# A change to a kernel

A Trainium2 kernel in raw Bass. Each change is traced through the code before it is run; then its result is given, and at the end why.

## The inputs

From the reference program:

~~~python
D_MODEL = 1024
BATCH = 1
SEQ = 256
DEPTH = 1
EPS = 1e-6
ROPE_THETA = 500000.0
Q_BLOCK = 128
MLA_HEADS = 8
MLA_Q_LORA = 256
MLA_KV_LORA = 128
MLA_NOPE = 64
MLA_ROPE = 32
MLA_V = 64
DSA_HEADS = 8
DSA_HEAD_DIM = 64
DSA_ROT = DSA_HEAD_DIM // 4
IDX_HEADS = 8
IDX_DIM = 64
IDX_ROT = IDX_DIM // 4
TOPK_MAX = 256
N_EXPERTS = 32
TOP_K = 4
D_FF = 1024
SWIGLU_LIMIT = 7.0
SWIGLU_ALPHA = 1.702
EXPERT_BLOCK = 256
IN_SPLITS = (MLA_Q_LORA, MLA_KV_LORA, MLA_ROPE,
             DSA_HEADS * DSA_HEAD_DIM, DSA_HEAD_DIM, DSA_HEAD_DIM,
             IDX_HEADS * IDX_DIM, IDX_DIM, IDX_HEADS,
             D_MODEL, D_MODEL)
D_IN = 256 + 128 + 32 + 512 + 64 + 64 + 512 + 64 + 8 + D_MODEL + D_MODEL
kernel_name = 'hybrid_mla_dsa_gated_moe_block'
_drawn_inputs = setup_inputs
def setup_inputs(seed: int = 0) -> dict:
    key = jax.random.key(seed)
    ks = jax.random.split(key, 20)
    f32 = jnp.float32
    L = DEPTH
    def nrm(k, shape, scale):
        return jax.random.normal(k, shape, f32) * scale
    def gain(k, shape):
        return 1.0 + 0.1 * jax.random.normal(k, shape, f32)
    return {
        'x': nrm(ks[0], (BATCH, SEQ, D_MODEL), 1.0),
        'positions': jnp.tile(jnp.arange(SEQ, dtype=jnp.int32)[None, :], (BATCH, 1)),
        'attn_norm_g': gain(ks[1], (L, D_MODEL)),
        'w_in': nrm(ks[2], (L, D_MODEL, D_IN), D_MODEL ** -0.5),
        'mla_q_norm_g': gain(ks[3], (L, MLA_Q_LORA)),
        'mla_w_uq': nrm(ks[4], (L, MLA_Q_LORA, MLA_HEADS * (MLA_NOPE + MLA_ROPE)), MLA_Q_LORA ** -0.5),
        'mla_kv_norm_g': gain(ks[5], (L, MLA_KV_LORA)),
        'mla_w_ukv': nrm(ks[6], (L, MLA_KV_LORA, MLA_HEADS * (MLA_NOPE + MLA_V)), MLA_KV_LORA ** -0.5),
        'w_branch_mla': nrm(ks[7], (L, MLA_HEADS * MLA_V, D_MODEL), (MLA_HEADS * MLA_V) ** -0.5),
        'w_branch_dsa': nrm(ks[8], (L, DSA_HEADS * DSA_HEAD_DIM, D_MODEL), (DSA_HEADS * DSA_HEAD_DIM) ** -0.5),
        'w_out': nrm(ks[9], (L, D_MODEL, D_MODEL), D_MODEL ** -0.5),
        'ffn_norm_g': gain(ks[10], (L, D_MODEL)),
        'router_w': nrm(ks[11], (L, D_MODEL, N_EXPERTS), D_MODEL ** -0.5),
        'router_b': nrm(ks[12], (L, N_EXPERTS), 0.01),
        'w_gate_up': nrm(ks[13], (L, N_EXPERTS, D_MODEL, 2 * D_FF), D_MODEL ** -0.5),
        'b_gate_up': nrm(ks[14], (L, N_EXPERTS, 2 * D_FF), 0.02),
        'w_down': nrm(ks[15], (L, N_EXPERTS, D_FF, D_MODEL), D_FF ** -0.5),
        'b_down': nrm(ks[16], (L, N_EXPERTS, D_MODEL), 0.02),
        'final_norm_g': gain(ks[17], (D_MODEL,)),
    }
def setup_inputs(seed=0):
    import zlib
    import numpy as np
    out = dict(_drawn_inputs(seed))
    spreads = {}
    factors = {'b_gate_up': 5.161, 'b_down': 5.973}
    for name, (base, spread) in spreads.items():
        noise = np.random.default_rng([zlib.crc32(name.encode()), seed]).standard_normal(out[name].shape)
        drawn = base * np.exp(spread * noise) if base else spread * noise
        out[name] = __import__('jax').numpy.asarray(drawn.astype(out[name].dtype))
    for name, factor in factors.items():
        out[name] = (out[name] * factor).astype(out[name].dtype)
    return out
~~~

## The kernel

This version passes the check below. Parts that the changes do not touch are left out, as marked.

~~~python
from contextlib import ExitStack
import numpy as np
import concourse.bass as bass
from concourse import mybir
ALU = mybir.AluOpType
ACT = mybir.ActivationFunctionType
AXX = mybir.AxisListType.X
F32 = mybir.dt.float32
F32R = mybir.dt.float32r
I32 = mybir.dt.int32
P = 128
TOKENS, D = 256, 1024
TT = TOKENS // P
EPS = 1e-6
# ... lines 15 to 19 left out
Q_LORA, KV_LORA, NOPE, ROPE, V_DIM = 256, 128, 64, 32, 64
QK = NOPE + ROPE
HD, ROT = 64, 16
# ... lines 23 to 29 left out
EXPERTS, EXP_K, FF = 32, 4, 1024
LIMIT, ALPHA = 7.0, 1.702
SLOTS = 64
CHUNKS = TOKENS // SLOTS
TABLE = EXPERTS * (CHUNKS + 1)
KC = D // P
BLK = 512
UNIT = KC * BLK
HALF = BLK // 2
RING = 6
FRONT_UNITS = 13
GU_UNITS, DN_UNITS = 4, 2
UNITS = GU_UNITS + DN_UNITS
SLOTS_W = 2 * UNITS
PARTS = {7: 2, 8: 2, 9: 4, 10: 4, 11: 4}
ORDER = (6, 7, 1, 8, 2, 3, 4, 9, 10, 5, 0, 11)
# ... lines 46 to 72 left out
def build(nc, x, positions, attn_norm_g, w_in, mla_q_norm_g, mla_w_uq, mla_kv_norm_g, mla_w_ukv,
# ... lines 74 to 77 left out
    with ctx:
        def sb(name, shape, dt=F32, scope=ctx):
            return scope.enter_context(nc.sbuf_tensor(name, shape, dt))
        def sem(name):
            return ctx.enter_context(nc.semaphore(name))
        cst = sb("cst", [P, KEPT])
        xs = sb("x_res", [P, TT, D])
        bias_gu = sb("bias_gu", [P, EXPERTS, 16])
        stat = sb("stat", [P, 16])
# ... lines 87 to 155 left out
        raw = sb("raw", [P, SLOTS_W, UNIT])
        gub = sb("gub", [P, 2, BLK])
        xT = sb("xT", [P, 4, 2, SLOTS])
        ev = sb("ev", [P, BLK])
# ... lines 160 to 164 left out
        scat = gated[:, :, :].rearrange("p t n -> p (t n)")
        final_g = raw[:, ORDER[0], 0:D]
        B = [ctx.enter_context(nc.psum_tensor(f"bank{i}", [P, BLK], F32)) for i in range(8)]
        ZB, TB, SB, VB = B[0:2], B[2:4], B[4:6], B[6:8]
        TURN = TB + SB
        IDX_BANKS = (SB, TB, SB)
        ACC, GU, PREP, DN = B[0:4], B[4:6], B[6], B[7]
        def const(name, rows=P):
# ... lines 173 to 188 left out
        part_in = {k: [sem(f"part_in{k}_{c}") for c in range(n - 1)] for k, n in PARTS.items()}
        raw_in = [sem(f"raw_in{i}") for i in range(SLOTS_W)]
        out_done = sem("out_done")
# ... lines 192 to 278 left out
        used = sem("used")
# ... lines 280 to 284 left out
        glu_ok = sem("glu_ok")
        lin_ok = sem("lin_ok")
        sig2_ok = sem("sig2_ok")
        prod_ok = sem("prod_ok")
        act_ok = sem("act_ok")
        dn_ev = sem("dn_ev")
        scat_ps = sem("scat_ps")
        sums_ok = sem("sums_ok")
        x1_in = sem("x1_in")
        yg_ok = sem("yg_ok")
        y_sq = sem("y_sq")
        y_ms = sem("y_ms")
# ... lines 297 to 303 stand in the diff
        w_uq_v = mla_w_uq[0].rearrange("(p c) n -> p c n", c=2)
        w_ukv_v = mla_w_ukv[0]
        w_br_v = [w[0].rearrange("(c p) n -> p c n", p=P) for w in (w_branch_mla, w_branch_dsa)]
# ... lines 307 to 312 stand in the diff
            return unit(n)[:, 0:KC * cols].rearrange("p (c n) -> p c n", c=KC)
        U_UP, U_G, U_BR, U_WO = 4, 5, 9, 11
        up_q = unit(U_UP)[:, 0:2 * HEADS * QK].rearrange("p (c n) -> p c n", c=2)
        up_kv = unit(U_UP)[:, 2 * HEADS * QK:2 * HEADS * QK + HEADS * (NOPE + V_DIM)]
        br_w = [unit(U_BR + i)[:, 0:4 * D].rearrange("p (c n) -> p c n", c=4) for i in range(2)]
        EXTRA = [16 if s in (1, U_UP % RING) else 0 for s in range(RING)]
        def landed_front(eng, n):
            eng.wait_ge(raw_in[n % RING], 16 * (n // RING + 1) + EXTRA[n % RING])
        def used_up(eng, n):
            if n < U_UP:
                eng.wait_ge(z_ps, 2 * n + 2)
# ... lines 324 to 327 left out
            elif n < U_WO:
                eng.wait_ge(br_ps, KC)
            else:
                eng.wait_ge(wo_ps, 3 + n - U_WO)
        FRONT_LOADS = [len([n for n in range(FRONT_UNITS) if n % RING == s]) for s in range(SLOTS_W)]
        def arrived(slot):
            return 16 * FRONT_LOADS[slot] + (EXTRA[slot] if slot < RING else 0)
        def landed_expert(eng, j, place):
            slot = ORDER[place % SLOTS_W]
            eng.wait_ge(raw_in[slot], 16 * j + (16 * (place // SLOTS_W + 1) + arrived(slot)))
            return raw[:, slot, :]
        def landed_part(eng, j, place, c):
            each = 4 // PARTS.get(place, 1)
            if c % each == 0 and c // each < PARTS.get(place, 1) - 1:
                eng.wait_ge(part_in[place][c // each], 16)
            elif c % each == 0:
                landed_expert(eng, j, place)
        def units_through_gate_up(i):
            if isinstance(i, int) and i == 0:
                return GU_UNITS
            return UNITS * i + (GU_UNITS - DN_UNITS)
        def units_through_down(i):
            return UNITS * i + (UNITS + GU_UNITS)
# ... lines 351 to 360 left out
        def _(sp):
            sp.dma_start(xs[:, 0, :], x[0, 0:P, :]).then_inc(x_in[0], 16)
            def load_front(n):
                if n >= RING:
                    used_up(sp, n - RING)
                done = raw_in[n % RING]
                if n == 0:
                    c0, w = Z_UNITS[0][0]
                    for cs, landed in zip(Z_FIRST, (*z_part, done)):
                        sp.dma_start(unit3(0, w)[:, cs, :], w_in_v[:, cs, c0:c0 + w]).then_inc(landed, 16)
                elif n == 1:
                    at = 0
                    for c0, w in Z_UNITS[1]:
                        sp.dma_start(unit3(1, 200)[:, :, at:at + w], w_in_v[:, :, c0:c0 + w]).then_inc(done, 16)
                        at += w
                elif n < 4:
                    c0, w = Z_UNITS[n][0]
                    sp.dma_start(unit3(n, w), w_in_v[:, :, c0:c0 + w]).then_inc(done, 16)
                elif n == U_UP:
                    sp.dma_start(up_kv, w_ukv_v).then_inc(done, 16)
                    sp.dma_start(up_q, w_uq_v).then_inc(done, 16)
                elif n < U_BR:
                    c0 = GATES_AT + (n - U_G) * BLK
                    sp.dma_start(unit3(n), w_in_v[:, :, c0:c0 + BLK]).then_inc(done, 16)
                elif n < U_WO:
                    sp.dma_start(br_w[n - U_BR], w_br_v[n - U_BR]).then_inc(done, 16)
                else:
                    c0 = (n - U_WO) * BLK
                    sp.dma_start(unit3(n), w_out_v[:, :, c0:c0 + BLK]).then_inc(done, 16)
            def load_gate_up(e, u, slot):
                sp.dma_start(raw[:, slot, :], w_gu_v[e, u // 2, :, u % 2 * UNIT:(u % 2 + 1) * UNIT]).then_inc(raw_in[slot], 16)
            def load_down(e, u, slot):
                sp.dma_start(raw[:, slot, :], w_dn_v[e, u]).then_inc(raw_in[slot], 16)
            load_front(0)
            sp.dma_start(xs[:, 1, :], x[0, P:2 * P, :]).then_inc(x_in[1], 16)
# ... lines 396 to 409 left out
            load_gate_up(0, 0, ORDER[0])
            sp.wait_ge(s_mx, 7)
            sp.wait_ge(pv_ps, 6)
            load_gate_up(0, 1, ORDER[1])
            used_up(sp, 7)
            load_gate_up(0, 2, ORDER[2])
            sp.wait_ge(s_mx, 12)
            load_gate_up(0, 3, ORDER[3])
            used_up(sp, 8)
            load_gate_up(1, 0, ORDER[4])
            sp.dma_start(rw[:, :, :], router_w[0].rearrange("(c p) n -> p c n", p=P)).then_inc(router_in, 16)
            for c in range(KC):
                sp.dma_start(g_ffn[:, c:c + 1], ffn_norm_g[0, c * P:(c + 1) * P].rearrange("(p a) -> p a", a=1)).then_inc(router_in, 16)
            used_up(sp, 9)
            load_gate_up(1, 1, ORDER[5])
            used_up(sp, 10)
            load_gate_up(1, 2, ORDER[6])
            load_gate_up(1, 3, ORDER[7])
            sp.wait_ge(br_ok, 2 * KC)
            load_down(0, 0, ORDER[8])
            used_up(sp, 11)
            load_down(0, 1, ORDER[9])
            used_up(sp, 12)
            load_gate_up(2, 0, ORDER[10])
            sp.wait_ge(lg_ps, 2)
            load_gate_up(2, 1, ORDER[11])
            def load_round(j, last):
                even = sp.snap((2 * j) % EXPERTS)
                odd = sp.snap((2 * j + 1) % EXPERTS)
                even_last = sp.snap((2 * j + (EXPERTS - 1)) % EXPERTS)
                even_next = sp.snap((2 * j + 2) % EXPERTS)
# ... lines 441 to 446 stand in the diff
                    for c in range(n):
                        at = slice(c * UNIT // n, (c + 1) * UNIT // n)
                        done = part_in[k][c] if c < n - 1 else raw_in[ORDER[k]]
                        sp.dma_start(raw[:, ORDER[k], at], src(at)).then_inc(done, 16)
                load(0, load_gate_up, even, 2)
                load(1, load_gate_up, even, 3)
                for u in range(DN_UNITS):
                    load(2 + u, load_down, even_last, u)
                if last:
                    for u in range(GU_UNITS):
# ... lines 457 to 464 stand in the diff
                    for u in range(DN_UNITS):
                        load(8 + u, load_down, even, u)
                    for u in range(DN_UNITS):
                        load(10 + u, load_gate_up, even_next, u)
            sp.wait_ge(n_ok, 1)
            pairs = sp.value_load(n_items[0:1, 1:2], min_val=EXPERTS // 2 - 2, max_val=EXPERTS * CHUNKS // 2 - 2) + 2
            with sp.Fori(1, pairs - 1) as j:
                load_round(j, False)
            load_round(pairs - 1, True)
            sp.wait_ge(used, SLOTS_W * pairs + (1 - SLOTS_W))
# ... lines 475 to 486 stand in the diff
            def gemm(o, lhs, rhs, n, start=True):
                for c in range(n):
                    mm = pe.matmul(o, lhs(c), rhs(c), start=start and c == 0, stop=c == n - 1)
                return mm
            def turned(o, src):
                return pe.transpose(o, src, ident)
            def open_clock(n):
                for _ in range(n):
                    pe.matmul(B[6][:, 0:P], work[:, 0, 0:P], work[:, 0, 0:P], start=True, stop=True)
            pe.wait_ge(warm_ok, 1)
            open_clock(5)
            pe.wait_ge(cst_in, 16)
            def turn_x(t):
                pe.wait_ge(x_in[t], 16)
                for c in range(KC):
                    tr = turned(B[2 + 2 * t + c // 4][:, (c % 4) * P:(c % 4 + 1) * P], xs[:, t, c:D:KC])
                    if c % 4 == 3:
                        tr.then_inc(hT_ps, 1)
            def spread_rstd():
                pe.wait_ge(diag_ok, TT)
                pe.wait_ge(rest_in, 16)
                for t in range(TT):
                    mm = pe.matmul(B[6][:, t * P:(t + 1) * P], const("ones"), diag[:, t, :], start=True, stop=True)
                mm.then_inc(rstd_ps, 1)
            z_n = 0
            def z_unit(n):
                nonlocal z_n
                w = sum(c for _, c in Z_UNITS[n])
                for t in range(TT):
# ... lines 516 to 523 left out
                    for c in range(KC):
# ... lines 525 to 532 left out
                        mm = pe.matmul(ZB[t][:, 0:w], hT[:, c, t * P:(t + 1) * P], unit3(n, w)[:, c, :],
                                       start=c == 0, stop=c == KC - 1)
                    mm.then_inc(z_ps, 1)
                    z_n += 1
            def scores(b):
                t, heads = BATCHES[b]
                w = P * (t + 1)
                for m, h in enumerate(heads):
                    mm = pe.matmul(SB[b % 2][:, m * w:(m + 1) * w], qmT[:, h, t * P:(t + 1) * P], kmT[:, h, 0:w],
                                   start=True, stop=True)
                mm.then_inc(s_ps, 1)
            def pair_scores(b, banks, signal):
                t = PAIR_BATCHES[b][0]
                w, n = P * (t + 1), len(PAIR_BATCHES[b][1])
                for m in range(n):
                    for k in range(2):
                        h = PAIR_BATCHES[b + k][1][m]
                        rows = slice(HD * k, HD * k + HD)
                        mm = pe.matmul(banks[k][:, m * w:(m + 1) * w], qT[rows, h // 2, t * P:(t + 1) * P], kT[rows, 0:w],
                                       start=True, stop=True)
                        if m == n - 1:
                            mm.then_inc(signal, 1)
# ... lines 555 to 565 left out
            def gate_block():
# ... lines 567 to 575 left out
                mm = gemm(ZB[g_n % 2][:, 0:TOKENS], lambda c: unit3(n)[:, c, a:a + P], lambda c: hT[:, c, :], KC)
                mm.then_inc(g_ps, 1)
# ... lines 578 to 619 left out
            for t in range(TT):
                at = slice(t * P, (t + 1) * P)
# ... lines 622 to 624 left out
                gemm(SB[1][:, 0:256], lambda c: c_qT[:, c, at], lambda c: up_q[:, c, BLK:768], 2).then_inc(up_ps, 1)
# ... lines 626 to 628 left out
                for j in range(2):
                    mm = gemm(VB[j][:, :], lambda c: c_kvT[:, at], lambda c: up_kv[:, j * BLK:(j + 1) * BLK], 1)
                mm.then_inc(up_ps, 1)
# ... lines 632 to 655 left out
            def turn_probs(b):
# ... lines 657 to 659 left out
                for m in range(4):
                    at = (m % 2) * 2 + m // 2 if b >= 8 else m
                    tr = turned(TB[b % 2][:, at * P:(at + 1) * P], prob[:, b % 2, m * P:(m + 1) * P])
                tr.then_inc(pT_ps, 1)
            def values(b):
                t, heads = BATCHES[b]
                pe.wait_ge(pT_ok, b + 1)
                for kt in range(t + 1):
                    for n, h in enumerate(heads):
                        m = n * (t + 1) + kt
                        half = V_DIM * (h % 2)
                        mm = pe.matmul(VB[t][half:half + V_DIM, (h // 2) * P:(h // 2 + 1) * P], v_ml[:, kt, h, :],
                                       probT[:, b % 2, m * P:(m + 1) * P], start=kt == 0, stop=kt == t)
                mm.then_inc(pv_ps, 1)
            def pair_values(b):
# ... lines 675 to 678 left out
                at = (heads[0] // 2) * P
                for kt in range(t + 1):
                    for k in range(2):
                        mm = pe.matmul(VB[t][V_DIM * k:V_DIM * (k + 1), at:at + n], z_kv[:, kt, HD:2 * HD],
                                       probT[:, (b + k) % 2, kt * n:(kt + 1) * n], start=kt == 0, stop=kt == t)
                        if kt == t:
                            mm.then_inc(pv_ps, 1)
# ... lines 686 to 721 left out
            def project(t, n, chunks=range(KC)):
                for c in chunks:
                    if t == 0 and n == 0:
                        pe.wait_ge(br_ok, 2 * (c + 1))
                    mm = pe.matmul(B[2 * t + n][:, :], mT[:, c, t * P:(t + 1) * P], unit3(U_WO + n)[:, c, :],
                                   start=c == 0, stop=c == KC - 1)
                if KC - 1 in chunks:
                    mm.then_inc(wo_ps, 1)
            def turn_x1(t, chunks, bank):
                pe.wait_ge(x1_ok, 2 * t + chunks[0] // 4 + 1)
# ... lines 732 to 734 left out
            def logits(t, chunks=range(KC)):
                for c in chunks:
                    mm = pe.matmul(B[t][:, 0:EXPERTS], x1T[:, c, t * P:(t + 1) * P], rw[:, c, :], start=c == 0, stop=c == KC - 1)
                if KC - 1 in chunks:
                    mm.then_inc(lg_ps, 1)
# ... lines 740 to 771 left out
            for t in range(TT):
                mm = pe.matmul(B[4][:, 0:EXPERTS], ones, sel[:, t, :], start=t == 0, stop=t == TT - 1)
            mm.then_inc(tot_ps, 1)
            def gather():
                for t in range(TT):
                    for half in range(2):
                        mm = pe.matmul(PREP[half * SLOTS:(half + 1) * SLOTS, :], onehot[:, t, :],
                                       xs[:, t, half * BLK:(half + 1) * BLK], start=t == 0, stop=t == TT - 1)
                mm.then_inc(gath_ps, 1)
            def turn_tokens(i):
                pe.wait_ge(gath_ev, i + 1)
                for c in range(4):
                    tr = turned(PREP[:, c * P:(c + 1) * P], ev[:, c:BLK:4])
# ... lines 785 to 795 left out
            pairs = pe.value_load(n_items[0:1, 1:2], min_val=EXPERTS // 2 - 2, max_val=EXPERTS * CHUNKS // 2 - 2) + 2
# ... lines 797 to 801 left out
            def scatter(i):
                pe.wait_ge(sc_ok, i + 1)
                pe.wait_ge(dn_ev, i + 1)
                for t in range(TT):
                    for half in range(2):
                        rows = slice(half * SLOTS, (half + 1) * SLOTS)
                        mm = pe.matmul(ACC[2 * t + half][:, :], scat[rows, t * P:(t + 1) * P], ev[rows, :],
                                       start=False, stop=True, skip_group_check=True)
                    mm.then_inc(scat_ps, 1)
            def start_sums():
                pe.wait_ge(gT_ok, 1)
                pe.wait_ge(bd_in, 16 * 5)
                for t in range(TT):
                    for n in range(2):
                        rows = slice((2 * t + n) * EXPERTS, (2 * t + n + 1) * EXPERTS)
                        mm = pe.matmul(ACC[2 * t + n][:, :], gateT[rows, t * P:(t + 1) * P], bd[rows, n * BLK:(n + 1) * BLK],
                                       start=True, stop=True)
                mm.then_inc(sums_ok, 1)
            def gate_up(j, odd, u, parted=False):
                i = 2 * j + odd
# ... lines 822 to 826 left out
                place = u if first else UNITS * odd - DN_UNITS + u
                w = raw[:, ORDER[place % SLOTS_W], :] if parted else landed_expert(pe, j, place)
                last = u == GU_UNITS - 1
                for k in range(2):
                    b, c = u // 2, 2 * (u % 2) + k
                    for pair in range(2):
                        if parted:
                            landed_part(pe, j, place, 2 * k + pair)
                        for half in range(2):
                            at = k * 2 * FF + pair * FF + half * BLK
                            mm = pe.matmul(GU[pair][half * SLOTS:(half + 1) * SLOTS, :], xT[:, c, b, :],
                                           w[:, at:at + BLK], start=u == 0 and k == 0, stop=last and k == 1)
                        if last and k == 1 and pair == 0:
                            mm.then_inc(glu_ps, 1)
                mm.then_inc(used, 1)
            def down(j, odd, u, parted=False, chunks=range(4)):
                i = 2 * j + odd
                pe.wait_ge(act_ok, i + 1)
                if u == 0 and (not isinstance(i, int) or i > 0):
                    pe.wait_ge(dn_ev, i)
                place = UNITS * odd + (UNITS + GU_UNITS - DN_UNITS) + u
                w = raw[:, ORDER[place % SLOTS_W], :] if parted else landed_expert(pe, j, place)
                for c in chunks:
                    if parted:
                        landed_part(pe, j, place, c)
                    for half in range(2):
                        at = c * D + half * BLK
                        mm = pe.matmul(DN[half * SLOTS:(half + 1) * SLOTS, :], actT[:, c, u, :], w[:, at:at + BLK],
# ... lines 855 to 887 stand in the diff
                    for c in range(4):
                        tr = turned(GU[pair][:, c * P:(c + 1) * P], ev_gu[:, pair, c:BLK:4])
                    tr.then_inc(turn_ps, 1)
            def next_tokens(i):
                pe.wait_ge(hot_ok, i + 2)
                if not isinstance(i, int) or i > 1:
                    pe.wait_ge(sc_ok, i - 1)
                gather()
            for u in range(GU_UNITS):
                gate_up(0, 0, u)
            next_tokens(0)
# ... lines 899 to 909 left out
            def item(j, odd):
                i = 2 * j + odd
                gate_up(j, odd, 0)
                turn_scatter(i - 2)
                gate_up(j, odd, 1)
                scatter(i - 2)
                gate_up(j, odd, 2)
                gate_up(j, odd, 3)
                next_tokens(i)
                down(j + (odd - 1), 1 - odd, 0)
                turn(i)
                turn_tokens(i + 1)
                down(j + (odd - 1), 1 - odd, 1)
            with pe.Fori(1, pairs - 1) as j:
                item(j, 0)
                item(j, 1)
            item(pairs - 1, 0)
            items = 2 * pairs
            gate_up(pairs - 1, 1, 0, True)
            turn_scatter(items - 3)
            gate_up(pairs - 1, 1, 1, True)
            scatter(items - 3)
            gate_up(pairs - 1, 1, 2, True)
            gate_up(pairs - 1, 1, 3, True)
            down(pairs - 1, 0, 0, True, range(2))
            turn(items - 1)
# ... lines 936 to 948 stand in the diff
            act.dma_start(cst[:, 0:P], consts[:, 0:P]).then_inc(cst_in, 16)
            act.dma_start(g_in[:, :], attn_norm_g[0].rearrange("(p c) -> p c", c=KC)).then_inc(g_in_in, 16)
            act.wait_ge(one_ok, 1)
            step(act.activation(stat[:, 15:16], stat[:, 14:15], ACT.Sqrt))
            for t in range(TT):
                act.wait_ge(x_in[t], 16)
                step(act.activation(sgT[:, 0:2, :, :].rearrange("p c a t -> p (c a t)"),
                                    xs[:, t, :], ACT.Square, accum_out=stat[:, t:t + 1]))
                act.copy(stat[:, 6:7], stat[:, t:t + 1]).then_inc(x_sq, 1)
                if t == 0:
                    for k in range(TT):
# ... lines 960 to 963 left out
                act.activation(stat[:, 4 + t:5 + t], stat[:, 2 + t:3 + t], ACT.Sqrt).then_inc(x_rt, 1)
            z_out = [lambda t: z_qi[:, t, :], lambda t: z_kv[:, t, :], lambda t: z_qb[:, t, :], lambda t: z_ml[:, t, :]]
            def z_evac(n):
                w = sum(c for _, c in Z_UNITS[n])
                for t in range(TT):
# ... lines 969 to 971 left out
                    act.activation(z_out[n](t), ZB[t][:, 0:w], ACT.Copy, scale=stat[:, t:t + 1]).then_inc(z_ok, 1)
# ... lines 973 to 977 left out
            for j in range(2):
                act.wait_ge(qi_ps, j + 1)
                act.copy(qT[:, 2 * j:2 * j + 2, :].rearrange("p j t -> p (j t)"), TB[j][:, :]).then_inc(qi_ok, 1)
            act.wait_ge(qi_ps, 3)
            act.copy(kT[:, :], VB[0][:, 0:TOKENS]).then_inc(qi_ok, 1)
            z_evac(3)
            g_n = 0
            def gate_evac():
                nonlocal g_n
                act.wait_ge(g_ps, g_n + 1)
                act.copy(sgT[:, g_n % KC, g_n // KC, :], ZB[g_n % 2][:, 0:TOKENS]).then_inc(g_ok, 1)
                g_n += 1
            for b in range(6):
# ... lines 991 to 993 left out
                act.activation(prob[:, b % 2, :], IDX_BANKS[b // 2][b % 2][:, :], ACT.Relu, scale=HD ** -0.5).then_inc(idx_rl, 1)
                if b - 1 in GATES_IDX:
                    gate_evac()
            for j in range(2):
                act.wait_ge(qd_ps, j + 1)
                act.copy(qT[:, 2 * j:2 * j + 2, :].rearrange("p j t -> p (j t)"), TB[j][:, :]).then_inc(qd_ok, 1)
            act.wait_ge(qd_ps, 3)
            act.copy(kT[:, :], VB[0][:, 0:TOKENS]).then_inc(qd_ok, 1)
            for t in range(TT):
                step(act.activation(probT[:, 0, 0:Q_LORA], z_ml[:, t, 0:Q_LORA],
                                    ACT.Square, accum_out=stat[:, 7 + t:8 + t]))
                step(act.activation(probT[:, 0, 0:KV_LORA], z_ml[:, t, Q_LORA:Q_LORA + KV_LORA],
                                    ACT.Square, accum_out=stat[:, 9 + t:10 + t]))
            act.copy(stat[:, 6:7], stat[:, 10:11]).then_inc(c_sq, 1)
            act.wait_ge(c_ms, 1)
            act.activation(stat[:, 7:11], stat[:, 7:11], ACT.Sqrt).then_inc(c_rt, 1)
# ... lines 1010 to 1013 left out
            for t in range(TT):
                act.wait_ge(up_ps, 2 * t + 1)
                q_flat = q_ml[:, t, :, :].rearrange("p h d -> p (h d)")
                act.activation(q_flat[:, 0:BLK], SB[0][:, :], ACT.Copy, scale=stat[:, 11 + t:12 + t]).then_inc(up_a, 1)
                act.activation(q_flat[:, BLK:768], SB[1][:, 0:256], ACT.Copy, scale=stat[:, 11 + t:12 + t]).then_inc(up_a, 1)
                act.wait_ge(up_ps, 2 * t + 2)
                for j in range(2):
                    src = VB[j][:, :].rearrange("p (h d) -> p h d", h=4)
                    act.activation(k_ml[:, t, 4 * j:4 * j + 4, 0:NOPE], src[:, :, 0:NOPE], ACT.Copy,
                                   scale=stat[:, 13 + t:14 + t]).then_inc(up_a, 1)
            gate_evac()
            for j in range(4):
                act.wait_ge(mT_ps, 2 * j + 1)
                act.copy(qmT[:, 2 * j:2 * j + 2, :].rearrange("p h t -> p (h t)"), TURN[2 * j % 4][0:QK, :]).then_inc(mq_ok, 1)
# ... lines 1028 to 1036 left out
            def out_of(b):
                if b % 6 in (1, 5):
                    act.wait_ge(pv_ps, b + 1)
                    t = BATCHES[b % 6][0]
                    to = mlaT if b < 6 else dsaT
                    act.copy(to[:, :, t * P:(t + 1) * P], VB[t][:, :].rearrange("p (j q) -> p j q", j=4)).then_inc(pv_ok, 1)
            exps(0)
            for b in range(12):
# ... lines 1045 to 1053 left out
                act.copy(probT[:, b % 2, :], TB[b % 2][:, :]).then_inc(pT_ok, 1)
            out_of(11)
            for mc in range(0, KC, 2):
                act.wait_ge(sg_ok, KC + mc + 2)
                act.activation(sgT[:, mc:mc + 2, :, :], sgT[:, mc:mc + 2, :, :], ACT.Sigmoid).then_inc(sig_ok, 1)
            def x1T_out(j, t, c0, n, bank):
                act.wait_ge(x1T_ps, j)
                act.copy(x1T[:, c0:c0 + n, t * P:(t + 1) * P], bank[:, 0:n * P].rearrange("p (c t) -> p c t", c=n)).then_inc(x1T_ok, 1)
            def x1_root(t):
                act.wait_ge(f_ms, t + 1)
                act.activation(stat[:, 4 + t:5 + t], stat[:, 2 + t:3 + t], ACT.Sqrt).then_inc(f_rt, 1)
            def x1_square(t, n):
                act.wait_ge(x1_ok, 2 * t + n + 1)
                at = slice(n * BLK, (n + 1) * BLK)
                act.activation(sq[:, at], xs[:, t, at], ACT.Square, scale=D ** -0.5,
                               accum_out=stat[:, 7 + 2 * t + n:8 + 2 * t + n]).then_inc(f_sq, 1)
# ... lines 1070 to 1082 left out
            def tokens_out(i):
                act.wait_ge(gath_ps, i + 1)
                act.copy(ev[:, :], PREP[:, :]).then_inc(gath_ev, 1)
            tokens_out(0)
            act.wait_ge(gT_ps, 1)
            act.copy(gateT[:, 0:TOKENS], B[3][:, 0:TOKENS]).then_inc(gT_ok, 1)
            act.wait_ge(n_ok, 1)
            items = act.value_load(n_items[0:1, 0:1], min_val=EXPERTS - 2, max_val=EXPERTS * CHUNKS - 2) + 2
            def scatter_out(i):
                act.wait_ge(sc_ps, i + 1)
                act.copy(scat, PREP[:, 0:TOKENS]).then_inc(sc_ok, 1)
            def glu_out(i):
# ... lines 1095 to 1097 left out
                act.copy(ev_gu[:, 0, :], GU[0][:, :]).then_inc(glu_ev, 1)
            def sigmoid(i):
                act.wait_ge(glu_ok, i + 1)
                act.activation(sig, glu, ACT.Sigmoid, scale=ALPHA).then_inc(sig2_ok, 1)
            def down_out(down_done):
                act.wait_ge(used, down_done)
                act.copy(ev[:, :], DN[:, :]).then_inc(dn_ev, 1)
# ... lines 1105 to 1108 left out
            tokens_out(2)
            sigmoid(1)
            down_out(units_through_down(0))
            with act.Fori(2, items - 1) as i:
                scatter_out(i - 2)
                glu_out(i)
                tokens_out(i + 1)
                sigmoid(i)
                down_out(units_through_down(i - 1))
            scatter_out(items - 3)
            glu_out(items - 1)
            sigmoid(items - 1)
# ... lines 1121 to 1153 stand in the diff
            def rotate(view, heads, half, every):
                ta, tb = (x[:, :, 0:heads, 0:2 * half] for x in (ropa, ropb))
                shape = [P, TT, heads, half]
                cos = trig[:, 0, :, 0:16:every].unsqueeze(2).to_broadcast(shape)
                sin = trig[:, 1, :, 0:16:every].unsqueeze(2).to_broadcast(shape)
                neg = nsin[:, :, 0:16:every].unsqueeze(2).to_broadcast(shape)
                x1, x2 = view[:, :, :, 0:half], view[:, :, :, half:2 * half]
                dve.tensor_tensor(ta[:, :, :, 0:half], x1, cos, ALU.mult)
                dve.tensor_tensor(ta[:, :, :, half:2 * half], x2, cos, ALU.mult)
                dve.tensor_tensor(tb[:, :, :, 0:half], x2, neg, ALU.mult)
                step(dve.tensor_tensor(tb[:, :, :, half:2 * half], x1, sin, ALU.mult))
                return dve.tensor_tensor(view, ta, tb, ALU.add)
            dve.memset(work[:, 0, 0:P], 0.0).then_inc(warm_ok, 1)
            dve.memset(stat[:, 14:15], 1.0).then_inc(one_ok, 1)
# ... lines 1168 to 1173 left out
            def x_rstd(t):
                dve.wait_ge(x_sq, t + 1)
                dve.tensor_scalar(stat[:, 2 + t:3 + t], stat[:, t:t + 1], 1.0 / D, EPS, ALU.mult, ALU.add).then_inc(x_ms, 1)
                dve.wait_ge(x_rt, t + 1)
                dve.reciprocal(stat[:, t:t + 1], stat[:, 4 + t:5 + t]).then_inc(x_rs, 1)
                dve.wait_ge(x_rs, t + 1)
                dve.tensor_scalar(diag[:, t, :], ident, stat[:, t:t + 1], None, ALU.mult).then_inc(diag_ok, 1)
# ... lines 1181 to 1193 left out
            step(dve.tensor_scalar(turns[:, 0], ang[:, 0], 1.0 / (2 * np.pi), 0.25, ALU.mult, ALU.add))
            step(dve.tensor_scalar(turns[:], turns[:], magic, None, ALU.add))
            step(dve.tensor_scalar(turns[:], turns[:], magic, None, ALU.subtract))
            rest = 2 * np.pi
            for _ in range(3):
                part = float((np.float32(rest).view(np.uint32) & np.uint32(0xFFFFF000)).view(np.float32))
                rest -= part
                step(dve.scalar_tensor_tensor(out=ang[:], in0=turns[:], scalar=-part, in1=ang[:], op0=ALU.mult, op1=ALU.add))
            step(dve.tensor_scalar(ang[:, 0], ang[:, 0], float(np.pi / 2), None, ALU.add))
# ... lines 1203 to 1217 left out
            for b in range(6):
# ... lines 1219 to 1221 left out
                for m, h in enumerate(heads):
# ... lines 1223 to 1225 left out
                    else:
                        ins = dve.scalar_tensor_tensor(out=score[:, t, 0:w], in0=src, scalar=w_idx[:, t, h:h + 1],
                                                       in1=score[:, t, 0:w], op0=ALU.mult, op1=ALU.add)
# ... lines 1229 to 1260 left out
            dve.tensor_scalar(stat[:, 9:11], stat[:, 9:11], 1.0 / KV_LORA, EPS, ALU.mult, ALU.add).then_inc(c_ms, 1)
# ... lines 1262 to 1268 left out
            dve.reciprocal(stat[:, 11:15], stat[:, 7:11]).then_inc(c_rs, 1)
# ... lines 1270 to 1273 left out
            for t in range(TT):
                dve.wait_ge(up_ps, 2 * t + 2)
                dve.wait_ge(up_a, 4 * t + 4)
                for j in range(2):
                    src = VB[j][:, :].rearrange("p (h d) -> p h d", h=4)
                    dve.tensor_scalar(v_ml[:, t, 4 * j:4 * j + 4, :], src[:, :, NOPE:NOPE + V_DIM],
                                      stat[:, 13 + t:14 + t], None, ALU.mult).then_inc(up_d, 1)
# ... lines 1281 to 1284 left out
            def masked(b):
                t, heads = (BATCHES + PAIR_BATCHES)[b]
                w, n = P * (t + 1), len(heads)
                scale = (QK if b < 6 else HD) ** -0.5
# ... lines 1289 to 1320 left out
            for mc in range(KC):
# ... lines 1322 to 1326 left out
                dve.tensor_tensor(mT[:, mc, :], sg[:, 0:TOKENS], sg[:, TOKENS:2 * TOKENS], ALU.add).then_inc(br_ok, 1)
            dve.wait_ge(router_in, 16 * (KC + 1))
# ... lines 1329 to 1331 left out
            def residual(t, n):
                dve.wait_ge(wo_ps, 2 * t + n + 1)
                at = slice(n * BLK, (n + 1) * BLK)
                dve.tensor_tensor(xs[:, t, at], xs[:, t, at], B[2 * t + n][:, :], ALU.add).then_inc(x1_ok, 1)
            def mean(t):
                dve.wait_ge(f_sq, 2 * t + 2)
                dve.tensor_scalar(stat[:, 2 + t:3 + t], stat[:, 7 + 2 * t:8 + 2 * t], stat[:, 8 + 2 * t:9 + 2 * t], EPS,
                                  ALU.add, ALU.add).then_inc(f_ms, 1)
# ... lines 1340 to 1395 left out
            for c in range(1, CHUNKS):
                last = dve.tensor_scalar(r_s[:, 0, c:c + 1], r_s[:, 0, 0:1], float(SLOTS * c), float(EXPERTS), ALU.is_gt, ALU.mult)
            step(last)
            step(dve.tensor_reduce(r_s[:, 0, 0:1], r_s[:, 0, 1:4], AXX, ALU.add))
            dve.tensor_scalar(n_items[:, 0:1], r_s[:, 0, 0:1], float(EXPERTS - 2), None, ALU.add)
            dve.tensor_scalar(n_items[:, 1:2], r_s[:, 0, 0:1], 0.5, float(EXPERTS // 2 - 2), ALU.mult, ALU.add).then_inc(n_ok, 1)
            dve.wait_ge(n_ok, 1)
            items = dve.value_load(n_items[0:1, 0:1], min_val=EXPERTS - 2, max_val=EXPERTS * CHUNKS - 2) + 2
# ... lines 1404 to 1406 left out
            def tokens_in(i):
                dve.wait_ge(xT_ps, i + 1)
                dve.tensor_tensor(xT[:, :, :, :], PREP[:, :].rearrange("p (c h s) -> p c h s", c=4, h=2),
                                  g_tok[:, :, :].rearrange("p h c -> p c h").unsqueeze(3).to_broadcast([P, 4, 2, SLOTS]),
                                  ALU.mult).then_inc(xT_ok, 1)
            def activate(i, last=False):
                e = i % EXPERTS if isinstance(i, int) else dve.snap(i % EXPERTS)
                def add_bias(pair):
                    dve.wait_ge(turn_ps, 2 * i + (pair + 1))
                    dve.tensor_tensor(gub[:, pair, :].rearrange("p (j s) -> p j s", s=SLOTS),
                                      GU[pair][:, :].rearrange("p (j s) -> p j s", s=SLOTS),
                                      bias_gu[:, bass.ds(e, 1), 8 * pair:8 * pair + 8].rearrange("p a j -> p (a j)")
                                      .unsqueeze(2).to_broadcast([P, 8, SLOTS]), ALU.add).then_inc(bias_ok, 1)
                    dve.wait_ge(bias_ok, 2 * i + (pair + 1))
                dve.wait_ge(used, units_through_gate_up(i))
                dve.tensor_copy(ev_gu[:, 1, :], GU[1][:, :]).then_inc(lin_ev, 1)
# ... lines 1423 to 1433 left out
                dve.scalar_tensor_tensor(out=lin, in0=lin, scalar=1.0, in1=glu, op0=ALU.add, op1=ALU.mult).then_inc(prod_ok, 1)
            def last_product(i):
                dve.wait_ge(prod_ok, i + 1)
                dve.wait_ge(sig2_ok, i + 1)
                dve.tensor_tensor(xT[:, :, :, :].rearrange("p c h s -> p (c h s)"), lin, sig, ALU.mult).then_inc(act_ok, 1)
            def product(i):
                dve.wait_ge(prod_ok, i + 1)
                dve.wait_ge(sig2_ok, i + 1)
                if not isinstance(i, int) or i > 0:
                    dve.wait_ge(used, units_through_down(i - 1))
# ... lines 1444 to 1451 left out
            for t in range(TT):
                for n in range(2):
                    at = slice(n * BLK, (n + 1) * BLK)
                    dve.tensor_tensor(ACC[2 * t + n][:, :], ACC[2 * t + n][:, :], xs[:, t, at], ALU.add).then_inc(x1_in, 1)
# ... lines 1456 to 1458 left out
            with dve.Fori(2, items - 1) as i:
                next_tokens(i)
                dve.wait_ge(scat_ps, 2 * i - 2)
                weigh_tokens(i - 1)
                activate(i)
                product(i)
            dve.wait_ge(scat_ps, 2 * items - 4)
            weigh_tokens(items - 2)
            activate(items - 1, last=True)
            last_product(items - 1)
            dve.wait_ge(scat_ps, 2 * items - 2)
            weigh_tokens(items - 1)
            dve.wait_ge(final_in, 32)
# ... lines 1472 to 1497 stand in the diff
            def rotate(view, heads, half, every):
                ta, tb = (x[:, :, 0:heads, 0:2 * half] for x in (ropc, ropd))
                shape = [P, TT, heads, half]
                cos = trig[:, 0, :, 0:16:every].unsqueeze(2).to_broadcast(shape)
                sin = trig[:, 1, :, 0:16:every].unsqueeze(2).to_broadcast(shape)
                neg = nsin[:, :, 0:16:every].unsqueeze(2).to_broadcast(shape)
                x1, x2 = view[:, :, :, 0:half], view[:, :, :, half:2 * half]
                pool.tensor_tensor(ta[:, :, :, 0:half], x1, cos, ALU.mult)
                pool.tensor_tensor(ta[:, :, :, half:2 * half], x2, cos, ALU.mult)
                pool.tensor_tensor(tb[:, :, :, 0:half], x2, neg, ALU.mult)
                step(pool.tensor_tensor(tb[:, :, :, half:2 * half], x1, sin, ALU.mult))
                return pool.tensor_tensor(view, ta, tb, ALU.add)
# ... lines 1510 to 1528 left out
            for g in range(2 * KC):
                pool.wait_ge(g_ok, g + 1)
                gate_of = sgT[:, g % KC, g // KC, :]
                pool.tensor_tensor(gate_of, gate_of, rstd_row, ALU.mult).then_inc(sg_ok, 1)
_INS = ['x', 'positions', 'attn_norm_g', 'w_in', 'mla_q_norm_g', 'mla_w_uq', 'mla_kv_norm_g', 'mla_w_ukv',
        'w_branch_mla', 'w_branch_dsa', 'w_out', 'ffn_norm_g', 'router_w', 'router_b',
        'w_gate_up', 'b_gate_up', 'w_down', 'b_down', 'final_norm_g']
def kernel(**inputs):
# ... lines 1537 to 1544 left out
    args.append(nc.dram_tensor("out_y", (1, TOKENS, D), F32, kind="ExternalOutput").ap())
# ... lines 1546 to 1548 left out
~~~

## The check

Each version is built for the chip and then run in the instruction-level simulator with its race detector on. The run must end, and the outputs must be finite and agree with the reference within bounds. A version can fail by a data race, a semaphore race, a deadlock, NaN or inf, wrong values, a read of memory that it has not written, or a refusal by the build. The simulator fills memory that was never written with NaN and refuses most reads of bytes that still belong to an earlier tile.

## Change 1, to the kernel above

~~~diff
--- before.py
+++ after.py
@@ -297,7 +297,8 @@
         y_rt = sem("y_rt")
         o_ok = sem("o_ok")
         fin_r = sem("fin_r")
-        half_ps = sem("half_ps")
+        last_ps = sem("last_ps")
+        crossed = sem("crossed")
         y_half = sem("y_half")
         o_act = sem("o_act")
         w_in_v = w_in[0].rearrange("(p c) n -> p c n", c=KC)
@@ -307,6 +308,7 @@
         w_out_v = w_out[0].rearrange("(c p) n -> p c n", p=P)
         w_gu_v = w_gate_up[0].rearrange("e (b p c) n -> e b p (c n)", b=2, c=4)
         w_dn_v = w_down[0].rearrange("e (b p c) n -> e b p (c n)", b=2, c=4)
+        w_dn_c = w_down[0].rearrange("e (b p c) n -> e b p c n", b=2, c=4)
         def unit(n):
             return front_raw[:, n % RING, :]
         def unit3(n, cols=BLK):
@@ -441,6 +443,13 @@
                 def load(k, start, e, u):
                     sp.wait_ge(used, SLOTS_W * j + (k + 1 - SLOTS_W))
                     start(e, u, ORDER[k])
+                def load_columns(k, e, q):
+                    sp.wait_ge(used, SLOTS_W * j + (k + 1 - SLOTS_W))
+                    for r in range(4):
+                        b, c = r // 2, 2 * (r % 2)
+                        to = raw[:, ORDER[k], 2 * r * BLK:(2 * r + 2) * BLK].rearrange("p (c n) -> p c n", c=2)
+                        done = part_in[k][r] if r < 3 else raw_in[ORDER[k]]
+                        sp.dma_start(to, w_dn_c[e, b, :, c:c + 2, q * BLK:(q + 1) * BLK]).then_inc(done, 16)
                 def load_parts(k, src):
                     sp.wait_ge(used, SLOTS_W * j + (k + 1 - SLOTS_W))
                     n = PARTS.get(k, 1)
@@ -457,8 +466,8 @@
                         load_parts(4 + u, lambda at: w_gu_v[odd, u // 2, :, u % 2 * UNIT + at.start:u % 2 * UNIT + at.stop])
                     for u in range(DN_UNITS):
                         load_parts(8 + u, lambda at: w_dn_v[even, u, :, at])
-                    for u in range(DN_UNITS):
-                        load_parts(10 + u, lambda at: w_dn_v[odd, u, :, at])
+                    for q in range(2):
+                        load_columns(10 + q, odd, q)
                 else:
                     for u in range(GU_UNITS):
                         load(4 + u, load_gate_up, odd, u)
@@ -475,12 +484,10 @@
             for n in range(2):
                 sp.dma_start(final_g[:, n * BLK:(n + 1) * BLK],
                              final_norm_g[n * BLK:(n + 1) * BLK].partition_broadcast(P)).then_inc(final_in, 16)
-            for n in range(2):
+            for k, (t, n) in enumerate(((0, 1), (0, 0), (1, 1))):
                 at = slice(n * BLK, (n + 1) * BLK)
-                sp.wait_ge(o_ok, n + 1)
-                sp.dma_start(out[0, 0:P, at], xs[:, 0, at]).then_inc(out_done, 16)
-            sp.wait_ge(o_ok, 3)
-            sp.dma_start(out[0, P:2 * P, 0:BLK], xs[:, 1, 0:BLK]).then_inc(out_done, 16)
+                sp.wait_ge(o_ok, k + 1)
+                sp.dma_start(out[0, t * P:(t + 1) * P, at], xs[:, t, at]).then_inc(out_done, 16)
             sp.wait_ge(out_done, 16 * 2 * TT)
         @block.tensor
         def _(pe):
@@ -855,33 +862,32 @@
                                        start=u == 0 and c == 0, stop=u == DN_UNITS - 1 and c == 3)
                 if 3 in chunks:
                     mm.then_inc(used, 1)
-            def last_down(j, u, chunks):
-                if u == 0:
+            def last_down(j, q, chunks):
+                if q == 0:
                     pe.wait_ge(act_ok, 2 * j + 2)
-                place = SLOTS_W - DN_UNITS + u
+                place = SLOTS_W - DN_UNITS + q
                 w = raw[:, ORDER[place], :]
-                for c in chunks:
-                    landed_part(pe, j, place, c)
-                    for q, bank in enumerate(GU):
-                        for half in range(2):
-                            at = c * D + half * BLK + q * HALF
-                            mm = pe.matmul(bank[half * SLOTS:(half + 1) * SLOTS, 0:HALF], xT[:, c, u, :], w[:, at:at + HALF],
-                                           start=u == 0 and c == 0, stop=u == DN_UNITS - 1 and c == 3)
-                        if u == DN_UNITS - 1 and c == 3 and q == 0:
-                            mm.then_inc(half_ps, 1)
-                    if c == 3:
+                for k in chunks:
+                    if k % 2 == 0:
+                        landed_part(pe, j, place, k // 2)
+                    for half in range(2):
+                        at = k * BLK + half * HALF
+                        mm = pe.matmul(GU[q][half * SLOTS:(half + 1) * SLOTS, 0:HALF], xT[:, k % 4, k // 4, :],
+                                       w[:, at:at + HALF], start=k == 0, stop=k == KC - 1)
+                    if k == KC - 1:
                         mm.then_inc(used, 1)
-            def last_scatter(i):
+            def last_scatter(i, q):
                 pe.wait_ge(sc_ok, i + 1)
-                for q in range(2):
-                    pe.wait_ge(dn_ev, i + (q + 1))
-                    for t in range(TT):
-                        for half in range(2):
-                            rows = slice(half * SLOTS, (half + 1) * SLOTS)
-                            mm = pe.matmul(ACC[2 * t + half][:, q * HALF:(q + 1) * HALF], scat[rows, t * P:(t + 1) * P],
-                                           ev[rows, q * HALF:(q + 1) * HALF], start=False, stop=True, skip_group_check=True)
-                        if q == 1:
-                            mm.then_inc(scat_ps, 1)
+                pe.wait_ge(dn_ev, i + (q + 1))
+                for k in range(2):
+                    if k:
+                        pe.wait_ge(crossed, 2 * q + 2)
+                    for half in range(2):
+                        t = k ^ half
+                        rows = slice(half * SLOTS, (half + 1) * SLOTS)
+                        mm = pe.matmul(ACC[2 * t + q][:, half * HALF:(half + 1) * HALF], scat[rows, t * P:(t + 1) * P],
+                                       ev[rows, q * HALF:(q + 1) * HALF], start=False, stop=True, skip_group_check=True)
+                        mm.then_inc((crossed, last_ps)[k], 1)
             def turn(i):
                 for pair in range(2):
                     pe.wait_ge((glu_ev, lin_ev)[pair], i + 1)
@@ -936,13 +942,15 @@
             down(pairs - 1, 0, 0, True, range(2, 4))
             down(pairs - 1, 0, 1, True)
             turn_scatter(items - 2)
-            last_down(pairs - 1, 0, range(2))
+            last_down(pairs - 1, 0, range(4))
             scatter(items - 2)
-            last_down(pairs - 1, 0, range(2, 4))
+            last_down(pairs - 1, 0, range(4, 8))
             last_down(pairs - 1, 1, range(2))
             turn_scatter(items - 1)
             last_down(pairs - 1, 1, range(2, 4))
-            last_scatter(items - 1)
+            last_scatter(items - 1, 0)
+            last_down(pairs - 1, 1, range(4, 8))
+            last_scatter(items - 1, 1)
         @block.scalar
         def _(act):
             step = stepper(act, act_step)
@@ -1121,33 +1129,33 @@
             down_out(units_through_down(items - 2))
             scatter_out(items - 2)
             step(act.activation(stat[:, 15:16], const("ones")[:, 0:1], ACT.Sqrt))
+            act.wait_ge(used, UNITS * items - 1)
+            act.copy(ev[:, 0:HALF], GU[0][:, 0:HALF]).then_inc(dn_ev, 1)
             scatter_out(items - 1)
-            act.wait_ge(half_ps, 1)
-            act.copy(ev[:, 0:HALF], GU[0][:, 0:HALF]).then_inc(dn_ev, 1)
-            act.wait_ge(used, UNITS * items)
-            act.copy(ev[:, HALF:BLK], GU[1][:, 0:HALF]).then_inc(dn_ev, 1)
             def squared(t, n):
                 act.activation(raw[:, ORDER[10 + n], t * BLK:(t + 1) * BLK], ACC[2 * t + n][:, :], ACT.Square,
                                scale=D ** -0.5, accum_out=stat[:, 7 + 2 * t + n:8 + 2 * t + n]).then_inc(y_sq, 1)
-            def y_root(t, n):
+            def y_root(t):
                 act.wait_ge(y_half, t + 1)
-                act.wait_ge(y_sq, 2 * t + 2)
-                act.activation(stat[:, 4 + t:5 + t], stat[:, 7 + 2 * t + n:8 + 2 * t + n], ACT.Sqrt,
+                act.wait_ge(y_sq, t + 3)
+                act.activation(stat[:, 4 + t:5 + t], stat[:, 8 + 2 * t:9 + 2 * t], ACT.Sqrt,
                                bias=stat[:, 2 + t:3 + t]).then_inc(y_rt, 1)
-            act.wait_ge(scat_ps, 2 * items - 1)
+            act.wait_ge(last_ps, 2)
             squared(0, 0)
+            act.wait_ge(yg_ok, 1)
+            squared(1, 0)
+            act.wait_ge(used, UNITS * items)
+            act.copy(ev[:, HALF:BLK], GU[1][:, 0:HALF]).then_inc(dn_ev, 1)
+            act.wait_ge(last_ps, 4)
             squared(0, 1)
-            y_root(0, 1)
-            act.wait_ge(scat_ps, 2 * items)
-            act.wait_ge(yg_ok, 1)
+            y_root(0)
+            act.wait_ge(yg_ok, 3)
             squared(1, 1)
-            act.wait_ge(yg_ok, 2)
-            squared(1, 0)
-            y_root(1, 0)
+            y_root(1)
             act.wait_ge(fin_r, 2)
-            act.activation(xs[:, 1, BLK:D], xs[:, 1, BLK:D], ACT.Copy, scale=stat[:, 1:2]).then_inc(o_act, 1)
+            act.activation(xs[:, 1, 0:BLK], xs[:, 1, 0:BLK], ACT.Copy, scale=stat[:, 1:2]).then_inc(o_act, 1)
             act.wait_ge(o_act, 1)
-            act.dma_start(out[0, P:2 * P, BLK:D], xs[:, 1, BLK:D]).then_inc(out_done, 16)
+            act.dma_start(out[0, P:2 * P, 0:BLK], xs[:, 1, 0:BLK]).then_inc(out_done, 16)
         @block.vector
         def _(dve):
             step = stepper(dve, dve_step)
@@ -1472,26 +1480,27 @@
             def with_gain(t, n):
                 at = slice(n * BLK, (n + 1) * BLK)
                 dve.tensor_tensor(xs[:, t, at], ACC[2 * t + n][:, :], final_g[:, at], ALU.mult).then_inc(yg_ok, 1)
-            def first_half(t, n):
-                dve.wait_ge(y_sq, 2 * t + 1)
-                dve.tensor_scalar(stat[:, 2 + t:3 + t], stat[:, 7 + 2 * t + n:8 + 2 * t + n], EPS, None, ALU.add).then_inc(y_half, 1)
+            def first_half(t):
+                dve.wait_ge(y_sq, t + 1)
+                dve.tensor_scalar(stat[:, 2 + t:3 + t], stat[:, 7 + 2 * t:8 + 2 * t], EPS, None, ALU.add).then_inc(y_half, 1)
             def inverse(t):
                 dve.wait_ge(y_rt, t + 1)
                 dve.reciprocal(stat[:, t:t + 1], stat[:, 4 + t:5 + t]).then_inc(fin_r, 1)
                 dve.wait_ge(fin_r, t + 1)
-            dve.wait_ge(scat_ps, 2 * items)
+            dve.wait_ge(last_ps, 2)
+            with_gain(1, 0)
+            first_half(0)
+            with_gain(0, 0)
+            first_half(1)
+            dve.wait_ge(last_ps, 4)
             with_gain(1, 1)
-            first_half(0, 0)
-            with_gain(1, 0)
             inverse(0)
-            for n in range(2):
-                at = slice(n * BLK, (n + 1) * BLK)
-                dve.scalar_tensor_tensor(out=xs[:, 0, at], in0=ACC[n][:, :], scalar=stat[:, 0:1], in1=final_g[:, at],
-                                         op0=ALU.mult, op1=ALU.mult).then_inc(o_ok, 1)
-            first_half(1, 1)
+            dve.scalar_tensor_tensor(out=xs[:, 0, BLK:D], in0=ACC[1][:, :], scalar=stat[:, 0:1], in1=final_g[:, BLK:D],
+                                     op0=ALU.mult, op1=ALU.mult).then_inc(o_ok, 1)
+            dve.wait_ge(yg_ok, 3)
+            dve.tensor_scalar(xs[:, 0, 0:BLK], xs[:, 0, 0:BLK], stat[:, 0:1], None, ALU.mult).then_inc(o_ok, 1)
             inverse(1)
-            dve.wait_ge(yg_ok, 2)
-            dve.tensor_scalar(xs[:, 1, 0:BLK], xs[:, 1, 0:BLK], stat[:, 1:2], None, ALU.mult).then_inc(o_ok, 1)
+            dve.tensor_scalar(xs[:, 1, BLK:D], xs[:, 1, BLK:D], stat[:, 1:2], None, ALU.mult).then_inc(o_ok, 1)
         @block.gpsimd
         def _(pool):
             step = stepper(pool, pool_step)
~~~

### Trace

1. The hunks in order.
 - Semaphores: `half_ps` goes; `last_ps` and `crossed` come.
 - `w_dn_c`: a five-dimensional view of `w_down`.
 - SP `load_columns`: fills slots `ORDER[10]` and `ORDER[11]` by output-column half; signals on `part_in` and `raw_in`.
 - SP output: order (0,1), (0,0), (1,1) on `o_ok`.
 - PE `last_down` and `last_scatter`: banks GU[q] and ACC, with `used`, `crossed`, `last_ps`.
 - PE tail: q=0 scatter moves ahead of the end of q=1's down.
 - ACT tail: copies to `ev`, squares, roots, output (1,0).
 - DVE tail: gains, halves, inverses, products.

2. Weight layout. `w_dn_c` sends row b*512 + p*4 + c to (b, p, c). For r=0, b=0 and c=0:2 go to 0:1024; for r=1, c=2:4 go to 1024:2048; for r=3, b=1 and c=2:4 go to 3072:4096, the end of UNIT=4096. So block k at k*512 is (b=k//4, c=k%4). PE reads `w[:, k*BLK + half*HALF : +HALF]` against `xT[:, k % 4, k // 4, :]`; the old pairing was `xT[:, c, u, :]` with u the b block. They match, and the columns delivered are q*512 + half*256 onward.

3. Does every chunk wait for its bytes? `PARTS` gives 4 for places 10 and 11, so `each` is 1. k=0,2,4 wait on `part_in[place][0..2]` at 16; k=6 goes through `landed_expert` on `raw_in`. Each part covers blocks 2r and 2r+1, so odd k is covered. The DMA count is four per slot, one of them on `raw_in`, as before the change. The slot-free wait on `used` is the same expression as in `load_parts`.

4. GU banks. q=0 accumulates in GU[0] columns 0:256, q=1 in GU[1]. `start=k == 0` is issued once per half; the halves are partitions 0-63 and 64-127, in different quadrants, so neither clears the other's bits (the Trainium skill, PSUM page, gives the zero region as bank × written quadrants). Could GU[1] be overwritten while its old data is read? The q=0 `act_ok` wait at 2j+2 = items follows the last activation, whose bias reads of GU precede the product, and PE keeps program order into q=1. Closed.

5. `used` counts. Before the last item's down, 4*items + 2*(items-1) = 6*items-2. k=7 of q=0 makes 6*items-1, k=7 of q=1 makes 6*items. ACT waits for exactly `UNITS * items - 1`, then `UNITS * items`. `scatter(items - 2)` still precedes q=0's range(4,8), so the copy into `ev[:, 0:HALF]` also follows the old scatter's read of `ev`: the skill's TensorE page states that matmuls complete in program order.

6. `dn_ev`: items-1 after `down_out` for items-2, items after the first new copy, items+1 after the second. `last_scatter` waits for items at q=0 and items+1 at q=1. The second copy writes columns 256:512 while q=0's scatter reads 0:256, so they are disjoint. Could moving the copy before `scatter_out(items - 1)` deadlock? It needs only q=0's last matmul, which stands before `turn_scatter(items - 1)` on PE. No cycle is visible; the unseen waits inside `turn_scatter` cannot hold back an earlier matmul.

7. Scatter targets and row tiles. GU row half holds columns q*512 + half*256; the target is ACC[2t+q][half*256 : +256], correct. k=0 writes ACC[q] from rows 0-63 and ACC[2+q] from rows 64-127; k=1 swaps the banks. Do two row tiles meet in a bank? The `crossed` wait is 2 at q=0 (two increments) and 4 at q=1 (two more), placed before both k=1 matmuls. Against `scatter(items - 2)`, which wrote ACC[2] from rows 0-63, the `dn_ev` wait descends from a later PE completion, so that write is over. The same chain orders ACC[1]. q=0's k=1 and q=1's k=0 touch different banks. Closed.

8. Readers of ACC. `last_ps` reaches 2 only when both k=1 matmuls of q=0 end, so ACC[0] and ACC[2] are final; PE then writes GU[1], ACC[1], ACC[3]. ACT squares ACC[0] while DVE gains ACC[2]. DVE reads ACC[0] after `first_half(0)` waits `y_sq` 1. ACT reads ACC[2] after `yg_ok` 1. At `last_ps` 4, ACT takes ACC[1] and DVE ACC[3]; ACT takes ACC[3] after `yg_ok` 3; DVE takes ACC[1] after `y_rt` 1, which follows `y_sq` 3. No bank has two readers at once.

9. Statistics. `y_sq` order is (0,0), (1,0), (0,1), (1,1). `first_half(0)` reads stat[7] at 1; `first_half(1)` reads stat[9] at 2. `y_root(0)` reads stat[8] at 3 with bias stat[2]; `y_root(1)` reads stat[10] at 4 with stat[3]. Each bias is under `y_half` t+1, and the same-engine reads are under semaphores. The scratch squares land in `ORDER[10]` after q=0's weights are consumed, and in `ORDER[11]` only after `last_ps` 4, past q=1's down. `final_g` sits in `ORDER[0]`, untouched, under `final_in` 32.

10. Does any wait in the tail circle? DVE's `first_half(1)` needs ACT's `squared(1, 0)`, which needs the first gain; ACT then needs `used` 6*items from PE; PE needs ACT's copy; DVE's `last_ps` 4 follows. `inverse(1)` needs `squared(1, 1)`, which needs `yg_ok` 3, already issued before `inverse(0)`. It ends.

11. Outputs. (0,1) is the direct product, o_ok 1. (0,0) scales `xs` gained at yg 2, after the `yg_ok` 3 wait, o_ok 2. (1,1) scales after `fin_r` 2, o_ok 3. ACT scales (1,0), gained at yg 1, after `fin_r` 2. SP sends the three in this order and ACT one: 4*16 = 64 = `16 * 2 * TT`. Early gains overwrite `xs`; the last `gather` there belongs to item items-1 and precedes its gate_up on PE, so it is over.

12. Removed names: no printed line still uses `half_ps`, and the printed `scat_ps` waits now stop at 2*items-2, which `scatter(items - 2)` supplies. New operands keep earlier shapes: fp32 matmuls at rows 0 and 64, one PSUM input per DVE instruction, three-dimensional DMAs. SBUF does not grow.

13. Weighing: no fault was found. The riskiest access is the crossed row tiles of `last_scatter` into ACC, closed by `pe.wait_ge(crossed, 2 * q + 2)` and the `dn_ev` wait. The forecast is that the run ends with correct values.

Verdict before the run: it passes the check (chance of passing: 88 in 100).

### Result

The version passed the check. It also gave the right result on a Trainium2 chip.

## Why change 1 passed

A near version failed with a data race:

~~~text
PsumBankConflict: PSUM bank conflict (core 0): PE WRITE(bank0) and the earlier PE WRITE(bank0) both use PSUM bank 0, partitions 0-31, and nothing orders them: the earlier instruction is PE instruction #2829 and engine PE is only synchronized with PE instructions through #2824. PSUM collision: two Tensor Engine matmuls from different row tiles (stationary operands at SBUF partitions 0 and 64, tiling mode 64x128) write the same PSUM bank quadrant (partitions 0-127 and 0-127) without ordering. The PE array runs different row tiles of one tiling mode concurrently; on trn2 this is NRT error 1004 (PSUM_COLLISION) at 4 or more fp32 columns per matmul and silently wrong sums at 1-2 columns.
[cut]
~~~

From that version to this one:

~~~diff
--- before.py
+++ after.py
@@ -299,4 +299,5 @@
         fin_r = sem("fin_r")
         last_ps = sem("last_ps")
+        crossed = sem("crossed")
         y_half = sem("y_half")
         o_act = sem("o_act")
@@ -879,10 +880,13 @@
                 pe.wait_ge(sc_ok, i + 1)
                 pe.wait_ge(dn_ev, i + (q + 1))
-                for t in range(TT):
+                for k in range(2):
+                    if k:
+                        pe.wait_ge(crossed, 2 * q + 2)
                     for half in range(2):
+                        t = k ^ half
                         rows = slice(half * SLOTS, (half + 1) * SLOTS)
                         mm = pe.matmul(ACC[2 * t + q][:, half * HALF:(half + 1) * HALF], scat[rows, t * P:(t + 1) * P],
                                        ev[rows, q * HALF:(q + 1) * HALF], start=False, stop=True, skip_group_check=True)
-                    mm.then_inc(last_ps, 1)
+                        mm.then_inc((crossed, last_ps)[k], 1)
             def turn(i):
                 for pair in range(2):
@@ -1137,5 +1141,5 @@
                 act.activation(stat[:, 4 + t:5 + t], stat[:, 8 + 2 * t:9 + 2 * t], ACT.Sqrt,
                                bias=stat[:, 2 + t:3 + t]).then_inc(y_rt, 1)
-            act.wait_ge(last_ps, 1)
+            act.wait_ge(last_ps, 2)
             squared(0, 0)
             act.wait_ge(yg_ok, 1)
@@ -1143,5 +1147,5 @@
             act.wait_ge(used, UNITS * items)
             act.copy(ev[:, HALF:BLK], GU[1][:, 0:HALF]).then_inc(dn_ev, 1)
-            act.wait_ge(last_ps, 3)
+            act.wait_ge(last_ps, 4)
             squared(0, 1)
             y_root(0)
~~~

The easiest place to break is `last_scatter`. The change makes both halves of a bank ACC[2 * t + q] come from different row tiles: `scat[rows, ...]` and `ev[rows, ...]` start at partition 0 for half 0 and 64 for half 1, while each output covers all 128 partitions. The near version looped `for t in range(TT)` with the two halves back to back, so ACC[q] took a matmul from row tile 0 and then one from row tile 64 with no wait between. Its message names this: two PE writes to bank 0 from partitions 0 and 64, unordered. Disjoint columns do not help, because the collision is per bank and quadrant.

The passing version sets `t = k ^ half`. At k=0 the two row tiles write ACC[q] and ACC[2+q]; at k=1 they swap. `pe.wait_ge(crossed, 2 * q + 2)` holds the second pair until both first matmuls have incremented `crossed`: 2 for q=0, 4 for q=1. The rule comes from the message and from the Trainium skill's PSUM page, which says different row tiles may not access one bank at the same time and that software must synchronise them.

`last_ps` still gets two increments per q, but both now come from the k=1 matmuls, the second from the one that finishes ACC[q], so ACT's waits go from 1 and 3 to 2 and 4; DVE's waits of 2 and 4 are not in the diff.

The trace in hindsight. The forecast was right. Step 7 decided it: it asked whether two row tiles meet in a bank and closed it with the `crossed` counts; step 8 recounted the `last_ps` readers. Step 8's "No bank has two readers at once" holds for the printed waits. Step 6 rested partly on the left-out body of `turn_scatter`, and step 4 on the partly left-out `activate`. Step 5 cites matmuls completing in program order; for writes to one bank quadrant across row tiles the message demands ordering, and here the `dn_ev` chain through ACT supplies it for `scatter(items - 2)`. The result settles the doubts over crossed writes, reordered squares and the tail's waits, on the simulator and, as reported, on a chip.

To carry over. When a change splits a PSUM bank's columns between matmuls of one tiling mode whose stationary operands start at different partitions, check that a semaphore wait or an explicit drain separates the two row tiles' writes to the same bank quadrant; disjoint columns and issue order are not enough.
